# A change to a kernel

A Trainium2 kernel in raw Bass. Each change is traced through the code before it is run; then its result is given, and at the end why.

## The inputs

From the reference program:

~~~python
D_MODEL = 1024
BATCH = 1
SEQ = 512
DEPTH = 1
MIX_WIDTH = D_MODEL
SSM_WIDTH = MIX_WIDTH // 2
SSM_GROUP = 16
SSM_GROUPS = SSM_WIDTH // SSM_GROUP
SSM_STATE = 64
ATTN_WIDTH = MIX_WIDTH - SSM_WIDTH
HEAD_DIM = 64
N_Q_HEADS = ATTN_WIDTH // HEAD_DIM
N_KV_HEADS = 2
Q_PER_KV = N_Q_HEADS // N_KV_HEADS
KV_WIDTH = N_KV_HEADS * HEAD_DIM
IN_WIDTH = SSM_WIDTH + ATTN_WIDTH + 2 * KV_WIDTH
WINDOW = 128
BLOCK = 128
ROPE_DIM = HEAD_DIM // 4
ROPE_THETA = 500000.0
D_FF = -(-8 * D_MODEL // (3 * 256)) * 256
NORM_EPS = 1e-6
DT_MIN = 1e-3
DT_MAX = 1e-1
MASK_VALUE = -1e30
DEPTH_2 = 2
N_MIXERS = 2
N_ATTN_LAYERS = (DEPTH_2 + 1) // 2
N_HGRN_LAYERS = DEPTH_2 // 2
ATTN_HEAD_DIM = 64
ATTN_HEADS = D_MODEL // ATTN_HEAD_DIM
DILATED_PATTERNS = ((128, 1), (512, 4), (2048, 16))
N_GROUPS = len(DILATED_PATTERNS)
ROPE_THETA_2 = 10000.0
HGRN_EXPAND = 128
HGRN_HEADS = D_MODEL // HGRN_EXPAND
HGRN_DK = HGRN_EXPAND
HGRN_DV = D_MODEL // HGRN_HEADS
HGRN_CHUNK = 64
def setup_inputs(seed=0):
    out = dict(first_inputs(seed))
    for name, value in second_inputs(seed + 1).items():
        if name != "x":
            out[name + "_2"] = value
    return out
def setup_inputs(seed=0):
    import zlib
    import numpy as np
    out = dict(_drawn_inputs(seed))
    spreads = {}
    factors = {'ssm_lambda_re': 200.0,
     'b_glu': 5.164,
     'attn_sinks': 7.005,
     'hgrn_norm_g_2': 67.866,
     'lb_logits_2': 8.0,
     'ssm_lambda_im': 35.104,
     'ssm_log_dt': 40.856,
     'ssm_b_re': 48.376,
     'ssm_b_im': 48.768,
     'ssm_c_re': 48.768,
     'ssm_c_im': 48.928}
    for name, (base, spread) in spreads.items():
        noise = np.random.default_rng([zlib.crc32(name.encode()), seed]).standard_normal(out[name].shape)
        drawn = base * np.exp(spread * noise) if base else spread * noise
        out[name] = __import__('jax').numpy.asarray(drawn.astype(out[name].dtype))
    for name, factor in factors.items():
        out[name] = (out[name] * factor).astype(out[name].dtype)
    return out
~~~

## The kernel

This version passes the check below. Parts that the changes do not touch are left out, as marked.

~~~python
from contextlib import ExitStack
import numpy as np
import concourse.bass as bass
from concourse import mybir
P = 128
T = 512
D = 1024
DC = D // P
TB = T // P
CLASSES = 4
assert CLASSES == TB
HALF = 512
# ... lines 13 to 43 left out
        self.before = before
# ... lines 45 to 66 left out
STAGES = plan()
# ... lines 68 to 72 left out
def build(nc, w, x_in, gains_in, lam_in, sink_in, bc_in, c_in, pos_in, iota_in, const_in, freq_in, mask_in, rope2_in,
# ... lines 74 to 82 left out
    XH_AT = WL_AT + 16 * KB
# ... lines 84 to 100 left out
    x_hi = at("x_hi", XH_AT, [DC, T], f32r)
# ... lines 102 to 154 left out
    ident, swap1, ones = (consts[:, n, :] for n in range(3))
    one = consts[:, 2, 0:1]
# ... lines 157 to 167 left out
    eps = extra("eps", [3])
    freq = extra("freq", [1])
    sq = extra("sq", [2, T])
    root = extra("root", [T])
    rstd = extra("rstd", [T])
# ... lines 173 to 198 left out
    acc, acc_sq = tmp[:, 0, :], tmp[:, 1, :]
    m1, m2, m_class = masks[:, 0:256], masks[:, 256:512], masks[:, 512:768]
    def gain(name, c):
        return gains[:, GAIN_AT[name] + c:GAIN_AT[name] + c + 1]
# ... lines 203 to 214 left out
    ps = nc.alloc_psum_tensor("ps", [P, 8, T], f32)
    SUM, MEAN, ROW = 7, 6, 6
    SPREAD_MEAN = 4
    SPREAD = {"pre_mix": SUM, "ssm": 3, "post_mix": 5, "pre_ffn": 4, "post_ffn": 5,
              "var_mix_a": 5, "var_ffn_a": 5, "var_mix_h": 5, "var_ffn_h": 5}
    NTH_SPREAD = {name: k for k, name in enumerate(SPREAD)}
    root4, rstd4, mean4, var4 = (by_token[:, n, :] for n in range(4))
# ... lines 222 to 229 left out
    LN = [(f"{kind}_{part}_{layer}", 8) for layer in "ah" for part in ("mix", "ffn") for kind in ("out", "res")]
    YB = counts([("glu", 4), ("w_out", 8), ("res_mix", 8), ("ffn", 8), ("res_ffn", 8)] + LN)
    HB = counts([("0", FFN1_PARTS[0]), ("1", FFN1_PARTS[1])] +
                [(f"{layer}{n}", FFN2_PART) for layer in "ah" for n in range(2)])
    SUMS = [("pre_mix", 8), ("ssm", 4), ("attn", 0), ("post_mix", 1), ("pre_ffn", 8), ("post_ffn", 1)]
    for part in ("mix_a", "ffn_a"):
        SUMS += [("mean_" + part, 0), ("var_" + part, 8)]
    SUMS += [(f"head{n}", 0) for n in range(HG_HEADS)]
    for part in ("mix_h", "ffn_h"):
        SUMS += [("mean_" + part, 0), ("var_" + part, 8)]
    SB = counts(SUMS)
    SK = {name: k for k, (name, _) in enumerate(SUMS)}
    SK_ROOT = counts([(name, 0 if name.startswith("mean") else 1) for name, _ in SUMS])
    ACCS = [("post_mix", "w_out"), ("post_ffn", "ffn"), ("mean_mix_a", "out_mix_a"), ("mean_ffn_a", "out_ffn_a"),
            ("mean_mix_h", "out_mix_h"), ("mean_ffn_h", "out_ffn_h")]
    ACC = {name: k for k, (name, _) in enumerate(ACCS)}
    MEANS = {name: k for k, (name, _) in enumerate(ACCS[2:])}
    PR = {name: k for k, name in enumerate(
        ["lr", "dt", "z", "k", "f", "e", "two_k", "em1", "mag", "th", "r", "r_turn", "r_hi", "r_lo", "sin", "sin_half",
         "c1", "am1", "ai", "den", "nr", "ni", "fr", "fi", "t0", "t1", "mag2", "mag4"])}
    def sem(name):
        return nc.alloc_semaphore(name)
# ... lines 252 to 257 left out
    xhi_ready = sem("xhi_ready")
    h_made = sem("h_made")
    xlo_ready = sem("xlo_ready")
    y_ready = sem("y_ready")
# ... lines 262 to 267 left out
    sq_ready = sem("sq_ready")
    sq_used = sem("sq_used")
    acc_ready = sem("acc_ready")
    acc_summed = sem("acc_summed")
    folded = sem("folded")
    var4_ready = sem("var4_ready")
# ... lines 274 to 279 stand in the diff
    mean_spread = sem("mean_spread")
    x_ready = [sem("x_ready0"), sem("x_ready1")]
    lam_ready = sem("lam_ready")
# ... lines 283 to 289 stand in the diff
    sines_ready = sem("sines_ready")
    steps_ready = sem("steps_ready")
    rope_begun = sem("rope_begun")
    turns_ready = sem("turns_ready")
    ca_half = sem("ca_half")
# ... lines 295 to 344 left out
    out_done = sem("out_done")
# ... lines 346 to 365 left out
    LO_SPLITS1 = {1: 0, 6: 1, 8: 2, 13: 3}
    GLUS1 = {8: 1, 11: 2, 14: 3}
    NEAR2 = [min(b, 1) + 1 for b in range(TB)]
    def shift_at(st):
# ... lines 370 to 375 stand in the diff
    def widest(st):
        return max(st.body) * st.kc * P
    def next_width(st, c):
        own = c < len(st.body) - 1 or st.trips > 1
        after = [s for s in STAGES.values() if s.before is st] if c == len(st.body) - 1 else []
        return max([widest(st)] * own + [widest(s) for s in after])
# ... lines 382 to 391 left out
    def run(eng, st, body):
        if st.trips == 1:
            body(0, False)
        elif st is LAST:
# ... lines 396 to 401 left out
    with nc.Block() as block:
        @block.sync
        def _(sp):
            def load_x():
                for half in range(2):
                    sp.dma_start(x_raw[:, 4 * half:4 * half + 4, :], x_in[:, 4 * half:4 * half + 4, :]) \
                      .then_inc(x_ready[half], 16)
            def load_small():
                sp.dma_start(freq[:, :], freq_in).then_inc(small_ready, 16)
                sp.dma_start(pos[:, :], pos_in).then_inc(small_ready, 16)
                sp.dma_start(iota[:, :], iota_in).then_inc(small_ready, 16)
                sp.dma_start(bc[:, :, :, :], bc_in).then_inc(small_ready, 16)
                sp.dma_start(c_re[:, :, :], c_in[:, 0]).then_inc(small_ready, 16)
                sp.dma_start(c_im[:, :, :], c_in[:, 1]).then_inc(small_ready, 16)
                sp.dma_start(mask_raw[:, :], mask_in).then_inc(small_ready, 16)
                sp.dma_start(sink[:, :], sink_in).then_inc(small_ready, 16)
            for name, st in STAGES.items():
                def load(i, last, st=st, src=w[name]):
                    for c, tiles in enumerate(st.body):
                        n = st.slab0 + c + len(st.body) * i
                        slot, width = (st.slab0 + c) % 2, tiles * st.kc * P
                        if st.slab0 + c >= 2:
                            sp.wait_ge(wlo_ready, n - 1)
                        row = c + len(st.body) * i
                        part = src[row, :, 0:width] if isinstance(row, int) else \
                            src[ds(row, 1), :, 0:width].rearrange("a p n -> p (a n)")
                        sp.dma_start(raw[:, slot, 0:width], part).then_inc(raw_ready[slot], 16)
# ... lines 429 to 433 left out
                if with_loop:
                    with sp.Fori(0, st.trips) as i:
                        load(i, False)
                else:
                    load(0, False)
                if name == "attn_out":
                    sp.wait_ge(p2_ready, TB * HEAD_PAIRS)
# ... lines 441 to 449 stand in the diff
            for pads in (ab_re, ab_neg, ca_re, ca_im):
                last = pool.memset(pads[:, :, :, :], 0.0)
            last.then_inc(pads_zero, 1)
            pool.wait_ge(mask_ready, 1)
            pool.memset(k_tau[:, :, :, :], 0.0).then_inc(kt_zero, 1)
            def accumulate(name, event):
                for c in range(DC - 1):
                    pool.wait_ge(y_ready, YB[event] + c + 1)
                    last = pool.tensor_tensor(acc_sq if c else acc, y[:, c, :], y[:, c, :], ALU.mult)
                    if c:
                        pool.drain()
                        last = pool.tensor_tensor(acc, acc, acc_sq, ALU.add)
                    if c < DC - 2:
                        pool.drain()
                last.then_inc(acc_ready, 1)
            def send(pa, old):
# ... lines 466 to 468 left out
                pool.sem_inc(sums_sent, 1)
                for b in range(TB):
                    pool.dma_start(far_stat[:, b, :, :], class_stat[32 * b:32 * b + 32, old, :, :, :]).then_inc(far_ready, 16)
            def second_lo(name):
                n0 = STAGES[name].slab0 + 1
                slot, width = n0 % 2, widest(STAGES[name]) if name != "hgrn_in" else SLAB // 2
                pool.wait_ge(wlo_ready, n0)
# ... lines 476 to 483 stand in the diff
            with pool.Fori(0, HEAD_PAIRS // 2 - 1) as i:
                send(2 * i + 1, 1)
# ... lines 486 to 491 stand in the diff
                slot, per = (st.slab0 + c) % 2, st.cum[-1]
                pe.wait_ge(wlo_ready, st.slab0 + c + 1 + len(st.body) * i)
                hi, lo = xs or (x_hi, x_lo)
                for m in range(st.body[c]):
# ... lines 496 to 498 left out
                    elif first(i) and t < 2:
                        bank_read(st, t)
                    elif st.free0 + t >= 2:
# ... lines 502 to 517 left out
            def first_slab(st, xs, ready, before, beside=None, chunks=None):
# ... lines 519 to 521 left out
                hi, lo = xs or (x_hi, x_lo)
# ... lines 523 to 536 left out
            def first_pair(st, ready, before, beside=None):
                pe.wait_ge(whi_ready, st.slab0 + 1)
                for c, k in PAIR_ORDER:
                    slot = (st.slab0 + c) % 2
                    if c == 0:
                        pe.wait_ge(xhi_ready, before + k + 1)
# ... lines 543 to 556 left out
                    for m in range(2):
                        o, a = ps[:, four_banks(st, 2 * c + m), :], (m * DC + k) * P
                        last = pe.matmul(o, w_hi[:, slot, a:a + P], x_lo[:, k, :], start=False, stop=k == DC - 1,
                                         skip_group_check=True)
# ... lines 561 to 601 left out
            def sum_chunk(name, n, c):
                if SK[name] and c == 0:
                    pe.wait_ge(root_ready, SK[name])
                j = SB[name] + c
                pe.wait_ge(sq_ready, j + 1)
                token_sum(SUM, sq[:, j % 2, :], c == 0, c == n - 1).then_inc(sq_used, 1)
            def token_sum(bank, src, start, stop):
                for b in range(TB):
                    last = pe.matmul(ps[:, bank, b:b + 1], src[:, b * P:(b + 1) * P], one, start=start and b == 0, stop=stop,
                                     skip_group_check=True)
                return last
            def spread(bank, column):
                for b in range(TB):
                    last = pe.transpose(ps[:, bank, b * P:(b + 1) * P], column[:, b:b + 1].to_broadcast([P, P]), ident)
                return last
# ... lines 617 to 633 stand in the diff
                token_sum(SUM, acc, True, False)
                pe.wait_ge(sq_ready, SB[name] + 1)
                token_sum(SUM, sq[:, SB[name] % 2, :], False, True).then_inc(sq_used, 1)
                spread_rstd(name)
            def turn_input(part):
                j, n = divmod(part, 2)
                if part == 0:
# ... lines 641 to 685 left out
            def input_sum(c):
                if c == 0:
                    pe.wait_ge(consts_ready, 16)
                pe.wait_ge(sq_ready, c + 1)
                token_sum(SUM, x_square[:, c, :], c == 0, c == DC - 1).then_inc(sq_used, 1)
# ... lines 691 to 710 left out
            def ssm_direct(i):
                for tau in range(STEP):
                    pe.matmul(ps[:, Y_BANKS[i], P * tau:T], k_tau[:, i, tau, :],
                              u[:, i, 0:STEP - tau, :].rearrange("p l c -> p (l c)"), start=tau == 0, stop=False,
                              skip_group_check=True)
# ... lines 716 to 802 left out
            def ssm_sum(chunks):
                for c in chunks:
                    if c == 0:
                        pe.wait_ge(tile_free["dve"], glu_st.free0 + 6)
                    pe.wait_ge(sq_ready, SB["ssm"] + c + 1)
                    token_sum(SSM_SUM, sq1[:, c, :], c == 0, c == 3).then_inc(sq_used, 1)
# ... lines 809 to 837 left out
            for c in range(4):
                for b in range(TB):
                    last = pe.transpose(ps[:, 4 + c, b * P:(b + 1) * P], o1_tok[:, b, c * P:(c + 1) * P], ident)
                last.then_inc(o1t_done, 1)
# ... lines 842 to 852 stand in the diff
                    dense("gate_up0", "gate_up", beside=beside_pair)
                else:
                    dense("gate_up1")
                dense(f"down{n}", None, (hid_hi, hid_lo), HB[str(n)])
# ... lines 857 to 979 left out
            def dense_normed(name, part, layer, xs=None, hid=None, operand=None, begun=0):
                st, mean, var = STAGES[name], f"mean_{part}_{layer}", f"var_{part}_{layer}"
                out, nth = YB[f"out_{part}_{layer}"], MEANS[mean]
# ... lines 983 to 988 left out
                for t in range(4 if paired else st.body[0], DC):
# ... lines 990 to 993 left out
                    elif m == 0 or paired and t == 5:
# ... lines 995 to 1000 left out
                    for k in range(st.kc):
                        if (t, k) == shift_point:
                            pe.wait_ge(root_ready, SK[mean])
                            pe.wait_ge(y_ready, out + 1)
                            pe.matmul(ps[:, SUM, :], ones, y[:, 0, :], start=True, stop=True).then_inc(acc_summed, 1)
                        if (t, k) == fold_at(st):
                            pe.wait_ge(root_ready, SK[mean] + 1)
                            pe.wait_ge(folded, nth + 1)
                            token_sum(MEAN, acc, True, False)
                            token_sum(SUM, acc_sq, True, False)
                        a = (m * st.kc + k) * P
                        pe.matmul(o, w_lo[:, slot, a:a + P], hi[:, k, :], start=k == 0, stop=False, skip_group_check=True)
                        pe.matmul(o, w_hi[:, slot, a:a + P], lo[:, k, :], start=False, stop=False, skip_group_check=True)
                        last = pe.matmul(o, w_hi[:, slot, a:a + P], hi[:, k, :], start=False, stop=k == st.kc - 1,
                                         skip_group_check=True)
                    last.then_inc(tile_done, 1)
                if paired:
                    pe.wait_ge(y_ready, out + DC - 1)
                    token_sum(MEAN, y[:, DC - 2, :], False, False)
                    j = SB[var] + DC - 2
                    pe.wait_ge(sq_ready, j + 1)
                    token_sum(SUM, sq[:, j % 2, :], False, False).then_inc(sq_used, 1)
                pe.wait_ge(y_ready, out + DC)
                token_sum(MEAN, y[:, DC - 1, :], False, True).then_inc(mean_ready, 1)
                j = SB[var] + DC - 1
                pe.wait_ge(sq_ready, j + 1)
                token_sum(SUM, sq[:, j % 2, :], False, True).then_inc(sq_used, 1)
                pe.wait_ge(mean4_ready, nth + 1)
                spread(SPREAD_MEAN, mean4).then_inc(mean_spread, 1)
                spread_rstd(var)
            def norm_and_ffn(layer, proj, up, down):
                dense_normed(proj, "mix", layer, operand=proj, begun=DC - 1, xs=(xo_hi, xo_lo) if layer == "h" else None)
                dense(f"{up}0", up)
                dense(f"{down}0", None, (hid_hi, hid_lo), HB[f"{layer}0"])
                dense(f"{up}1")
                dense_normed(f"{down}1", "ffn", layer, xs=(hid_hi, hid_lo), hid=HB[f"{layer}1"])
            norm_and_ffn("a", "attn_out", "up_a", "down_a")
            st = STAGES["hgrn_in"]
            O_BANK = SUM
            def hgrn_tile(hd, par, j, chunks):
# ... lines 1041 to 1048 left out
                for k in chunks:
                    a = (m * DC + k) * P
                    pe.matmul(o, w_lo[:, slot, a:a + P], x_hi[:, k, :], start=k == 0, stop=False)
                    pe.matmul(o, w_hi[:, slot, a:a + P], x_lo[:, k, :], start=False, stop=False)
                    last = pe.matmul(o, w_hi[:, slot, a:a + P], x_hi[:, k, :], start=False, stop=k == DC - 1)
                if DC - 1 in chunks:
                    last.then_inc(tile_done, 1)
            def step(hd, par, project, attend):
# ... lines 1057 to 1081 left out
                if attend:
# ... lines 1083 to 1096 left out
                    for b in range(TB):
                        sl = slice(b * P, (b + 1) * P)
                        pe.matmul(ps[:, O_BANK, sl], tmp[:, 3, sl], v_htok[:, b, :], start=b == 0, stop=False,
                                  skip_group_check=True)
# ... lines 1101 to 1121 left out
            def first_triple():
                pe.wait_ge(whi_ready, st.slab0 + 1)
                for c, k in TRIPLE_ORDER:
                    slot, js = (st.slab0 + c) % 2, (0, 1) if c == 0 else (2,)
                    if c == 0:
                        pe.wait_ge(xhi_ready, XB["hgrn_in"] + k + 1)
# ... lines 1128 to 1141 left out
                    for j in js:
                        o, a = ps[:, four_banks(st, j), :], (j % 2 * DC + k) * P
                        last = pe.matmul(o, w_hi[:, slot, a:a + P], x_lo[:, k, :], start=False, stop=k == DC - 1,
                                         skip_group_check=True)
# ... lines 1146 to 1163 left out
        def _(act):
# ... lines 1165 to 1167 left out
            def split_hi(st, c, i, unready=False):
# ... lines 1169 to 1174 left out
                act.activation(w_hi[:, slot, 0:width], raw[:, slot, 0:width], ACT.Copy).then_inc(whi_ready, 1)
            def part_hi(event, c, src, scale=1.0):
                act.activation(chunk(x_hi, c), src, ACT.Copy, scale=scale).then_inc(xhi_ready, 1)
            def square(name, c, src):
                j = SB[name] + c
                if j >= 2:
                    act.wait_ge(sq_used, j - 1)
                act.activation(sq[:, j % 2, :], src, ACT.Square).then_inc(sq_ready, 1)
# ... lines 1183 to 1198 left out
            for c in range(DC):
                act.activation(x_square[:, c, :], x_raw[:, c, :], ACT.Square).then_inc(sq_ready, 1)
# ... lines 1201 to 1213 left out
            act.drain()
            act.activation(tmp[:, 0, :], tmp[:, 1, :], ACT.Copy, bias=ROUND, scale=float(1 / TWO_PI))
            act.drain()
            act.activation(tmp[:, 0, :], tmp[:, 0, :], ACT.Copy, bias=-ROUND).then_inc(turns_ready, 1)
# ... lines 1218 to 1222 left out
            act.activation(ident_b[:, :], ident, ACT.Copy).then_inc(mask_ready, 1)
            def sin_cos(co, si, angle, unit):
                act.activation(co, angle, ACT.Abs, scale=unit)
                act.activation(si, angle, ACT.Sin, scale=unit)
                act.drain()
# ... lines 1228 to 1233 left out
            for j in range(STEP):
                for n, sign in enumerate((1.0, -1.0)):
                    act.wait_ge(lw_done, 2 * j + n + 1)
                    act.activation(lw[:, n, STEP - 1 - j, :, :].rearrange("p a c -> p (a c)"), ps[:, 2 + n, :],
                                   ACT.Copy, scale=sign).then_inc(lw_ready, 1)
# ... lines 1239 to 1254 left out
            for i in range(4):
                if i == 2:
                    act.wait_ge(vt1_done, 1)
                    act.activation(v1_tok[:, :, :].rearrange("p a c -> p (a c)"), ps[:, 2, :], ACT.Copy).then_inc(vt1_ready, 1)
# ... lines 1259 to 1262 left out
                act.drain()
                part_hi("w_glu", i, glu_in(i))
            st = STAGES["w_glu"]
            def gate(c, i):
# ... lines 1267 to 1271 left out
                act.drain()
                act.activation(tmp[:, c, :], tmp[:, c, :], ACT.Copy, bias=0.5, scale=0.5).then_inc(gate_ready, 1)
            def ssm_square(c):
                act.wait_ge(y_ready, YB["glu"] + c + 1)
                act.activation(sq1[:, c, :], y[:, c, :], ACT.Square).then_inc(sq_ready, 1)
            act.activation(half_glu, gains[:, GAIN_AT["b_glu"] + 4:GAIN_AT["b_glu"] + 8], ACT.Copy, scale=0.5)
            act.drain()
# ... lines 1279 to 1294 left out
            def row_square(b):
                act.wait_ge(o1_ready, 13 + b)
                act.drain()
# ... lines 1298 to 1302 left out
            act.wait_ge(sq_used, SB["ssm"] + 4)
            act.wait_ge(rstd_ready, SK_ROOT["ssm"])
            act.activation(root4, ps[:, SSM_SUM, 0:TB], ACT.Sqrt, bias=eps[:, 0:1], scale=1.0 / HALF).then_inc(root_ready, 1)
            row_square(3)
            act.drain()
            act.wait_ge(rstd_ready, SK_ROOT["attn"])
            act.wait_ge(rstd_spread, NTH_SPREAD["ssm"] + 1)
            act.activation(root4, mean4, ACT.Sqrt, bias=eps[:, 0:1], scale=1.0 / HALF).then_inc(root_ready, 1)
# ... lines 1311 to 1314 left out
            for c in range(4):
                act.wait_ge(o1t_done, c + 1)
                part_hi("w_out", 4 + c, ps[:, 4 + c, :], gain("g_attn", c))
# ... lines 1318 to 1335 left out
            act.wait_ge(y_ready, YB["w_out"] + DC)
            square("post_mix", 0, y[:, DC - 1, :])
            take_root("post_mix", 1, D)
            split_hi(STAGES["gate_up0"], 0, 0)
            for c in range(DC):
# ... lines 1341 to 1351 stand in the diff
                    act.wait_ge(gate_scaled, HB[str(n)] + k + 1)
                    act.activation(tmp[:, 2, :], tmp[:, 0, :], ACT.Silu).then_inc(silu_ready, 1)
                    act.wait_ge(hid_pre, HB[str(n)] + k + 1)
                    if n:
                        act.wait_ge(tile_done, st.tile0)
                    act.activation(chunk(hid_hi, k), tmp[:, 3, :], ACT.Copy).then_inc(hid_half, 1)
                rest(f"gate_up{n}", gated)
                rest(f"down{n}")
            act.wait_ge(y_ready, YB["ffn"] + DC)
            square("post_ffn", 0, y[:, DC - 1, :])
            take_root("post_ffn", 1, D)
            st = STAGES["attn_in"]
            split_hi(st, 0, 0)
            for c in range(DC):
                act.wait_ge(y_ready, YB["res_ffn"] + c + 1)
# ... lines 1367 to 1369 left out
            def attention(p, sub, i, project, attend):
                old, pa = 1 - sub, p - 1
                for j in range(10):
                    if first(p) and j == 0:
                        split_hi(st, 1, 0)
                    if project and j <= 8 and j % 2 == 0 and not (first(p) and j <= 2):
# ... lines 1376 to 1379 left out
                        act.activation(w_hi[:, n0 % 2, :], raw[:, n0 % 2, :], ACT.Copy).then_inc(whi_ready, 1)
# ... lines 1381 to 1386 left out
                    if attend and j in (1, 3, 5, 7):
# ... lines 1388 to 1390 left out
                        for hh in range(2):
                            act.activation(p2[:, hh, 0:near * P], ps[:, 2 + hh, 0:near * P], ACT.Exp,
                                           bias=near_max[:, old, hh, b:b + 1], scale=0.125,
                                           accum_out=near_sum[:, old, hh, b:b + 1])
                            last = act.activation(p2[:, hh, near * P:(near + 2) * P], ps[:, 2 + hh, 2 * P:4 * P], ACT.Exp,
                                                  bias=class_stat[:, old, b, hh, 0:1], scale=0.125,
# ... lines 1397 to 1424 left out
            def value_out(p, sub, t):
                act.wait_ge(vt2_done, 3 * p + t // 3 + 1)
                act.activation(v_tok[:, sub, t // 3, :, :].rearrange("p a c -> p (a c)"), ps[:, 7, :],
                               ACT.Copy).then_inc(vtok_ready, 1)
            def mix_weights(nth):
                act.wait_ge(mix_half, nth)
# ... lines 1431 to 1442 left out
            def hidden(key):
                def body(st, c, i):
                    for m in range(2):
# ... lines 1446 to 1450 left out
                        act.drain()
                        act.activation(chunk(hid_hi, k), tmp[:, t % 2, :], ACT.Square).then_inc(hid_half, 1)
                return body
            def flat_trips(st, body):
                paired = st.name in OUT_PAIRED
                if paired:
# ... lines 1457 to 1459 left out
                    for half, done in enumerate((half_hi, whi_ready)):
                        cols = slice(SLAB // 2 * half, SLAB // 2 * half + SLAB // 2)
                        act.activation(w_hi[:, slot, cols], raw[:, slot, cols], ACT.Copy).then_inc(done, 1)
# ... lines 1463 to 1469 left out
            def normed_out(name, layer, part):
                st, var, out = STAGES[name], f"var_{part}_{layer}", YB[f"out_{part}_{layer}"]
                nth = MEANS[f"mean_{part}_{layer}"]
                shift, _ = shift_at(st)
                def body(c, i):
                    for m in range(st.body[c]):
                        t = st.cum[c] + m + st.cum[-1] * i
                        if t == shift:
                            act.wait_ge(acc_summed, nth + 1)
                            act.activation(root[:, :], ps[:, SUM, :], ACT.Copy, scale=1.0 / P).then_inc(root_ready, 1)
                        if t >= shift:
                            for d in range(shift + 1) if t == shift else (t,):
                                act.wait_ge(y_ready, out + max(d, shift) + 1)
                                square(var, d, y[:, d, :])
# ... lines 1484 to 1498 stand in the diff
                normed(layer, "mix", n, up)
                rest(f"{up}0", hidden(f"{layer}0"))
                rest(f"{down}0")
                rest(f"{up}1", hidden(f"{layer}1"))
# ... lines 1503 to 1509 stand in the diff
                slot, width = (st.slab0 + c) % 2, SLAB // 2 if n == 0 else SLAB
                act.wait_ge(raw_ready[slot], 16 * ((st.slab0 + c) // 2 + 1 + 2 * i))
                act.wait_ge(tile_done, st.tile0 + 3 * hd + 2 * n)
                act.activation(w_hi[:, slot, 0:width], raw[:, slot, 0:width], ACT.Copy).then_inc(whi_ready, 1)
# ... lines 1514 to 1520 left out
            def step(hd, par, i, project, attend):
# ... lines 1522 to 1529 left out
                if attend:
                    act.wait_ge(ht_done, a + 1)
                    act.activation(k_tok[:, :, :].rearrange("p a c -> p (a c)"), ps[:, 3, :], ACT.Copy)
                    act.activation(v_htok[:, :, :].rearrange("p a c -> p (a c)"), ps[:, 4, :], ACT.Copy) \
# ... lines 1534 to 1549 left out
                if project:
                    act.wait_ge(tile_done, st.tile0 + 3 * hd + 3)
                    act.activation(hg_v[:, par, :], banks[2], ACT.Copy).then_inc(tile_free["act"], 1)
                if attend:
                    act.drain()
                    act.wait_ge(rstd_ready, SK_ROOT["head0"] + a)
                    act.activation(root4, mean4, ACT.Sqrt, bias=eps[:, 0:1], scale=1.0 / P).then_inc(root_ready, 1)
            def head_hi(hd):
                act.wait_ge(oht_done, hd + 1)
                act.activation(chunk(xo_hi, hd), ps[:, 5, :], ACT.Copy, scale=gains[:, ds(GAIN_AT["g_hgrn"] + hd, 1)]) \
                   .then_inc(xhi_ready, 1)
# ... lines 1561 to 1570 left out
        def _(dve):
            tt, ts, stt, settle = dve.tensor_tensor, dve.tensor_scalar, dve.scalar_tensor_tensor, dve.drain
# ... lines 1573 to 1585 left out
            def part_lo(event, c, src):
                dve.wait_ge(xhi_ready, XB[event] + c + 1)
                tt(chunk(x_lo, c), src, chunk(x_hi, c).bitcast(f32), ALU.subtract).then_inc(xlo_ready, 1)
            def part_lo_gain(event, c, src, scale):
                dve.wait_ge(xhi_ready, XB[event] + c + 1)
                stt(x_lo[:, c, :], src, scale, x_hi[:, c, :].bitcast(f32), ALU.mult, ALU.subtract).then_inc(xlo_ready, 1)
            def invert(name):
                dve.wait_ge(root_ready, SK[name] + 1)
                dve.reciprocal(rstd4, root4).then_inc(rstd_ready, 1)
                dve.wait_ge(rstd_spread, NTH_SPREAD[name] + 1)
# ... lines 1596 to 1635 left out
            tt(w_lo[:, 0, :], raw[:, 0, :], w_hi[:, 0, :].bitcast(f32), ALU.subtract).then_inc(wlo_ready, 1)
# ... lines 1637 to 2039 left out
            def weights_end(pair, sub):
# ... lines 2041 to 2048 left out
                for n in range(2):
                    part, inverse = (mix[:, k, :].rearrange("p (h b) -> p h b", h=2).unsqueeze(3).to_broadcast([P, 2, TB, 64])
# ... lines 2051 to 2149 left out
            def normed_out(name, layer, part):
                st, var, nth = STAGES[name], f"var_{part}_{layer}", MEANS[f"mean_{part}_{layer}"]
                shift, _ = shift_at(st)
# ... lines 2153 to 2167 left out
                def fold(c):
                    tt(acc, y[:, 0, :] if c == 1 else acc, y[:, c, :], ALU.add)
                    j = SB[var] + c
                    dve.wait_ge(sq_ready, j + 1)
                    tt(acc_sq, sq[:, (j - 1) % 2, :] if c == 1 else acc_sq, sq[:, j % 2, :], ALU.add) \
                        .then_inc(sq_used, 2 if c == 1 else 1)
                    settle()
                def body(c, i):
                    for m in range(st.body[c]):
# ... lines 2177 to 2186 left out
                        dve.sem_inc(y_ready, 1)
                        if paired and t < 2:
                            third_lo(t)
                        if t == shift - 1:
                            dve.wait_ge(root_ready, SK[f"mean_{part}_{layer}"] + 1)
# ... lines 2192 to 2201 left out
                        if t == last_fold:
                            dve.sem_inc(folded, 1)
# ... lines 2204 to 2214 left out
            def layer_norm(layer, part, n, after):
                name, var, nth = f"mean_{part}_{layer}", f"var_{part}_{layer}", MEANS[f"mean_{part}_{layer}"]
                mean, scale = ps[:, SPREAD_MEAN, :], ps[:, SPREAD[var], :]
                dve.wait_ge(mean_ready, nth + 1)
                ts(mean4, ps[:, MEAN, 0:TB], 1.0 / D, None, ALU.mult).then_inc(mean4_ready, 1)
                settle()
                tt(var4, mean4, mean4, ALU.mult)
                settle()
                dve.wait_ge(sq_used, SB[var] + DC)
                stt(var4, ps[:, SUM, 0:TB], 1.0 / D, var4, ALU.mult, ALU.subtract).then_inc(var4_ready, 1)
                dve.wait_ge(root_ready, SK[var] + 1)
                dve.reciprocal(rstd4, root4).then_inc(rstd_ready, 1)
                dve.wait_ge(mean_spread, nth + 1)
                for c in range(2):
                    tt(y[:, c, :], y[:, c, :], mean, ALU.subtract)
                settle()
                dve.wait_ge(rstd_spread, NTH_SPREAD[var] + 1)
                if not after:
                    last_chunks(mean, scale)
                    return
                for c in range(2):
                    tt(y[:, c, :], y[:, c, :], scale, ALU.mult).then_inc(y_ready, 1)
                settle()
                for c in range(2):
                    ts(h[:, c, :], y[:, c, :], gain(f"ln_{part}_g{n}", c), gain(f"ln_{part}_b{n}", c), ALU.mult, ALU.add)
                    settle()
                    part_lo(after, c, h[:, c, :])
                tt(y[:, 2, :], y[:, 2, :], mean, ALU.subtract)
                settle()
                for c in range(2, DC):
                    tt(y[:, c, :], y[:, c, :], scale, ALU.mult).then_inc(y_ready, 1)
                    if c + 1 < DC:
                        tt(y[:, c + 1, :], y[:, c + 1, :], mean, ALU.subtract)
                    if c > 2:
                        chunk_lo(after, c - 1)
                    settle()
                chunk_lo(after, DC - 1)
            def chunk_lo(after, c):
# ... lines 2253 to 2263 stand in the diff
                rest(f"{up}0", hidden(f"{layer}0"))
                rest(f"{down}0", tiles(residual))
                rest(f"{up}1", hidden(f"{layer}1"))
                normed_out(f"{down}1", layer, "ffn")
                layer_norm(layer, "ffn", n, after)
# ... lines 2269 to 2272 left out
            tt(lbp[:, 2, :], l0, lbp[:, 4, :], ALU.subtract)
            tt(lbp[:, 3, :], l1, lbp[:, 4, :], ALU.subtract).then_inc(lb_half, 1)
# ... lines 2275 to 2285 left out
            def split_next(hd, par, n):
# ... lines 2287 to 2289 left out
                tt(w_lo[:, slot, cols], raw[:, slot, cols], w_hi[:, slot, cols].bitcast(f32), ALU.subtract) \
                    .then_inc(head_half if n == 1 else wlo_ready, 1)
            def head_lo(hd):
                dve.wait_ge(xhi_ready, XB["hgrn_out"] + hd + 1)
                stt(chunk(xo_lo, hd), ps[:, 5, :], gains[:, ds(GAIN_AT["g_hgrn"] + hd, 1)], chunk(xo_hi, hd).bitcast(f32),
                    ALU.mult, ALU.subtract).then_inc(xlo_ready, 1)
            def final(hd):
                return isinstance(hd, int) and hd == HG_HEADS - 1
            def scale_head(a):
                dve.wait_ge(root_ready, SK["head0"] + a + 1)
                dve.reciprocal(rstd4, root4).then_inc(rstd_ready, 1)
                settle()
                tt(hg_tok[:, :, :], ps[:, SUM, :].rearrange("p (b f) -> p b f", b=TB),
                   rstd4.unsqueeze(2).to_broadcast([P, TB, P]), ALU.mult).then_inc(oh_ready, 1)
# ... lines 2304 to 2425 left out
    for layer, name in enumerate(("a", "h")):
# ... lines 2427 to 2434 left out
    for layer in range(2):
# ... lines 2436 to 2469 left out
~~~

## The check

Each version is built for the chip and then run in the instruction-level simulator with its race detector on. The run must end, and the outputs must be finite and agree with the reference within bounds. A version can fail by a data race, a semaphore race, a deadlock, NaN or inf, wrong values, a read of memory that it has not written, or a refusal by the build. The simulator fills memory that was never written with NaN and refuses most reads of bytes that still belong to an earlier tile.

## Change 1, to the kernel above

~~~diff
--- before.py
+++ after.py
@@ -274,6 +274,7 @@
     mean_ready = sem("mean_ready")
     root_ready = sem("root_ready")
     result_ready = sem("result_ready")
+    stats_kept, tail_ready, result4 = sem("stats_kept"), sem("tail_ready"), sem("result4")
     rstd_ready = sem("rstd_ready")
     rstd_spread = sem("rstd_spread")
     mean4_ready = sem("mean4_ready")
@@ -283,7 +284,7 @@
     gains_ready = sem("gains_ready")
     consts_ready = sem("consts_ready")
     small_ready = sem("small_ready")
-    row_ready, row_turned = sem("row_ready"), sem("row_turned")
+    squares_ready, squares_summed = sem("squares_ready"), sem("squares_summed")
     eps_ready = sem("eps_ready")
     mask_ready = sem("mask_ready")
     turn_ready = sem("turn_ready")
@@ -370,6 +371,7 @@
         return (1, 4) if st.body[0] == 1 else (2, 2)
     def fold_at(st):
         return (DC - 1, st.kc - 6 if st.body[0] == 1 else st.kc - 2)
+    LAST_ORDER = (0, 1, 2, 5, 3, 6, 7)
     H_MADE = {"up_a": 0, "hgrn_in": DC - 2, "up_h": 2 * (DC - 2)}
     def joins(p):
         return not (isinstance(p, int) and p < 2)
@@ -441,9 +443,13 @@
                     sp.wait_ge(weights_ready, HEAD_PAIRS - 1)
                     for b in range(TB // 2):
                         sp.dma_start(far_stat[:, b, :, :], class_stat[32 * b:32 * b + 32, 1, :, :, :]).then_inc(last_far[0], 16)
-            for c in range(DC):
-                sp.wait_ge(result_ready, c + 1)
+            for n, c in enumerate(LAST_ORDER[:-1]):
+                sp.wait_ge(result_ready, n + 1)
                 sp.dma_start(out[:, c, :], h[:, c, :]).then_inc(out_done, 16)
+            sp.wait_ge(result4, 1)
+            sp.dma_start(out[:, 4, :], h[:, 4, :]).then_inc(out_done, 16)
+            sp.wait_ge(result_ready, DC - 1)
+            sp.dma_start(out[:, LAST_ORDER[-1], :], h[:, LAST_ORDER[-1], :]).then_inc(out_done, 16)
             sp.wait_ge(out_done, 16 * DC)
         @block.gpsimd
         def _(pool):
@@ -476,8 +482,19 @@
                 pool.wait_ge(whi_ready, n0 + 1)
                 pool.tensor_tensor(w_lo[:, slot, 0:width], raw[:, slot, 0:width], w_hi[:, slot, 0:width].bitcast(f32),
                                    ALU.subtract).then_inc(wlo_ready, 1)
+            def gather_squares(name):
+                j = SB[name]
+                pool.wait_ge(sq_ready, j + 2)
+                pool.tensor_tensor(acc, sq[:, j % 2, :], sq[:, (j + 1) % 2, :], ALU.add).then_inc(sq_used, 2)
+                for c in range(2, DC):
+                    pool.drain()
+                    pool.wait_ge(sq_ready, j + c + 1)
+                    last = pool.tensor_tensor(acc, acc, sq[:, (j + c) % 2, :], ALU.add).then_inc(sq_used, 1)
+                pool.drain()
+                pool.sem_inc(squares_ready, 1)
             accumulate(*ACCS[0])
             second_lo("gate_up0")
+            gather_squares("pre_ffn")
             accumulate(*ACCS[1])
             second_lo("attn_in")
             send(0, 0)
@@ -486,6 +503,13 @@
                 send(2 * i + 2, 0)
             for name in ("up_a0", "hgrn_in", "up_h0"):
                 second_lo(name)
+            pool.wait_ge(stats_kept, 1)
+            for c in range(5, DC):
+                pool.tensor_tensor(y[:, c, :], y[:, c, :], root[:, :], ALU.subtract)
+            pool.drain()
+            pool.wait_ge(stats_kept, 2)
+            for c in range(5, DC):
+                pool.tensor_tensor(y[:, c, :], y[:, c, :], rstd[:, :], ALU.mult).then_inc(tail_ready, 1)
         @block.tensor
         def _(pe):
             def slab(st, c, i, xs=None):
@@ -617,17 +641,10 @@
             def spread_rstd(name):
                 pe.wait_ge(rstd_ready, SK_ROOT[name] + 1)
                 spread(SPREAD[name], rstd4).then_inc(rstd_spread, 1)
-            def row_sum(name, k):
-                if k == 0:
-                    pe.wait_ge(root_ready, SK[name])
-                pe.wait_ge(sq_ready, SB[name] + k + 1)
-                pe.matmul(ps[:, SUM, :], ones, sq[:, (SB[name] + k) % 2, :], start=k == 0, stop=k == DC - 1).then_inc(sq_used, 1)
-            def turn_row(nth):
-                pe.wait_ge(row_ready, nth)
-                for b in range(TB):
-                    last = pe.matmul(ps[:, ROW, b:b + 1], root[0:1, b * P:(b + 1) * P], one[0:1, :], start=b == 0, stop=True,
-                                     skip_group_check=True)
-                last.then_inc(row_turned, 1)
+            def gathered_sum(name):
+                pe.wait_ge(root_ready, SK[name])
+                pe.wait_ge(squares_ready, 1)
+                token_sum(SUM, acc, True, True).then_inc(squares_summed, 1)
             def acc_sum(name):
                 pe.wait_ge(root_ready, SK[name])
                 pe.wait_ge(acc_ready, ACC[name] + 1)
@@ -842,11 +859,9 @@
             dense("w_out", "w_out", begun=2)
             acc_sum("post_mix")
             def beside_pair(c, k):
-                if c == 0:
-                    row_sum("pre_ffn", k)
-                elif k == 4:
-                    turn_row(1)
-                elif k == 6:
+                if (c, k) == (1, 4):
+                    gathered_sum("pre_ffn")
+                if (c, k) == (1, 6):
                     spread_rstd("pre_ffn")
             for n in range(2):
                 if n == 0:
@@ -1341,11 +1356,9 @@
                 act.wait_ge(y_ready, YB["res_mix"] + c + 1)
                 part_hi("gate_up", c, h[:, c, :], gain("g_pre_ffn", c))
                 square("pre_ffn", c, h[:, c, :])
-            act.wait_ge(sq_used, SB["pre_ffn"] + DC)
-            act.activation(root[0:1, :], ps[0:1, SUM, :], ACT.Copy).then_inc(row_ready, 1)
+            act.wait_ge(squares_summed, 1)
+            act.activation(root4, ps[:, SUM, 0:TB], ACT.Sqrt, bias=eps[:, 0:1], scale=1.0 / D).then_inc(root_ready, 1)
             split_hi(STAGES["gate_up0"], 1, 0)
-            act.wait_ge(row_turned, 1)
-            act.activation(root4, ps[:, ROW, 0:TB], ACT.Sqrt, bias=eps[:, 0:1], scale=1.0 / D).then_inc(root_ready, 1)
             for n in range(2):
                 def gated(st, c, i, n=n):
                     k = c + 2 * i
@@ -1484,15 +1497,26 @@
                 flat_trips(st, body)
                 act.wait_ge(var4_ready, nth + 1)
                 act.activation(root4, var4, ACT.Sqrt, bias=eps[:, 1:2], scale=1.0).then_inc(root_ready, 1)
+            def last_normed():
+                var, nth = "var_ffn_h", MEANS["mean_ffn_h"]
+                act.wait_ge(mean_spread, nth + 1)
+                act.activation(root[:, :], ps[:, SPREAD_MEAN, :], ACT.Copy).then_inc(stats_kept, 1)
+                act.wait_ge(rstd_spread, NTH_SPREAD[var] + 1)
+                act.activation(rstd[:, :], ps[:, SPREAD[var], :], ACT.Copy).then_inc(stats_kept, 1)
+                for c in LAST_ORDER:
+                    if c < 5:
+                        act.wait_ge(y_ready, YB["res_ffn_h"] + c + 1)
+                    else:
+                        act.wait_ge(tail_ready, c - 4)
+                    act.activation(h[:, c, :], y[:, c, :], ACT.Identity, scale=gain("ln_ffn_g1", c), bias=gain("ln_ffn_b1", c)) \
+                       .then_inc(result_ready, 1)
             def normed(layer, part, n, after):
                 for c in range(DC):
                     act.wait_ge(y_ready, YB[f"res_{part}_{layer}"] + c + 1)
                     g, b = gain(f"ln_{part}_g{n}", c), gain(f"ln_{part}_b{n}", c)
-                    if after:
-                        act.activation(x_hi[:, c, :], y[:, c, :], ACT.Identity, scale=g, bias=b).then_inc(xhi_ready, 1)
-                    if c > 1 or not after:
-                        act.activation(h[:, c, :], y[:, c, :], ACT.Identity, scale=g, bias=b) \
-                           .then_inc(h_made if after else result_ready, 1)
+                    act.activation(x_hi[:, c, :], y[:, c, :], ACT.Identity, scale=g, bias=b).then_inc(xhi_ready, 1)
+                    if c > 1:
+                        act.activation(h[:, c, :], y[:, c, :], ACT.Identity, scale=g, bias=b).then_inc(h_made, 1)
             def norm_and_ffn(layer, proj, up, down, n, after):
                 normed_out(proj, layer, "mix")
                 split_hi(STAGES[f"{up}0"], 0, 0)
@@ -1503,7 +1527,9 @@
                 normed_out(f"{down}1", layer, "ffn")
                 if after:
                     split_next(0, 0, 0, 0)
-                normed(layer, "ffn", n, after)
+                    normed(layer, "ffn", n, after)
+                else:
+                    last_normed()
             def split_next(hd, par, i, n):
                 st = STAGES["hgrn_in"]
                 c = 2 * par + n + 1
@@ -2253,11 +2279,13 @@
                 dve.wait_ge(h_made, H_MADE[after] + c - 1)
                 part_lo(after, c, h[:, c, :])
             def last_chunks(mean, scale):
-                for c in range(DC):
+                for c in range(5):
                     tt(y[:, c, :], y[:, c, :], scale, ALU.mult).then_inc(y_ready, 1)
-                    if c + 2 < DC:
+                    if c + 2 < 5:
                         tt(y[:, c + 2, :], y[:, c + 2, :], mean, ALU.subtract)
                         settle()
+                settle()
+                ts(h[:, 4, :], y[:, 4, :], gain("ln_ffn_g1", 4), gain("ln_ffn_b1", 4), ALU.mult, ALU.add).then_inc(result4, 1)
             def norm_and_ffn(layer, proj, up, down, n, after):
                 normed_out(proj, layer, "mix")
                 layer_norm(layer, "mix", n, up)
~~~

### Trace

1. The hunks in order.
- Semaphores `stats_kept`, `tail_ready`, `result4` are added; `row_ready`, `row_turned` become `squares_ready`, `squares_summed`.
- `LAST_ORDER = (0, 1, 2, 5, 3, 6, 7)`, seven chunks, chunk 4 absent.
- SP: the stores follow `LAST_ORDER`, and chunk 4 waits on `result4`.
- Pool: `gather_squares` writes `acc` (`tmp[:, 0, :]`) from `sq`, touching `sq_ready`, `sq_used`, `squares_ready`. A tail normalises `y[:, 5:8]` with `root` and `rstd`.
- PE: `row_sum` and `turn_row` give way to `gathered_sum` (bank 7, columns 0:4), called at (1, 4); `spread_rstd` at (1, 6).
- ACT: the pre_ffn root is read from bank `SUM` and moves ahead of `split_hi(gate_up0, 1, 0)`. `last_normed` copies banks 4 and 5 into `root` and `rstd`, then writes `h`.
- DVE: `last_chunks` covers chunks 0 to 4 and writes `h[:, 4, :]`.

2. Counts in `gather_squares`. `SB` runs pre_mix 0, ssm 8, attn 12, post_mix 12, pre_ffn 13, post_ffn 21, so j = 13. `sq_used` is 13 after the post_mix sum.
- Square c=0 (j=13, slot 1) waits `sq_used >= 12`; c=1 (j=14, slot 0) waits for 13.
- Pool waits `sq_ready >= 15`, adds slots 1 and 0, and takes `sq_used` to 15.
- Square c=2 (j=15, slot 1) waits for 14, met only by the jump to 15; c=3 waits for 15.
- Pool c=2 waits `sq_ready >= 16`, reads slot 15 % 2 = 1, `sq_used` 16. Square c=4 (j=17, slot 1) waits for 16.
- Pool c=7 waits for 21, reads slot 0, `sq_used` 21, equal to `SB["post_ffn"]`.

Can PE and Pool increments of `sq_used` mix? Pool's first add follows square j=14, which waited for 13, PE's last increment. The next PE increment follows `sq_ready` 22. Each wait value has one producer.

3. Reuse of `acc`. The earlier reader is `token_sum(SUM, acc, True, False)` in `acc_sum("post_mix")`. The increment to `sq_used` 13 sits on the last matmul of the following `token_sum`, and the Trainium skill ("TensorE: Matmul & The Clock Gate") states that matmuls end in program order. Square j=14 waits for 13 and Pool waits for that square, so the overwrite follows the read. Pool's read-after-write on `acc` has `pool.drain()` before each add and before `sem_inc(squares_ready, 1)`. Later users of `tmp[:, 0, :]`: the gate scaling needs the pre_ffn rstd, which follows `squares_summed`, the end of PE's read of `acc`. The DVE lines that write that gate are left out.

4. `gathered_sum` and the moved root. Bank 7 is written after `root_ready >= SK["pre_ffn"]` = 4, the post_mix root that last read it. `token_sum(SUM, acc, True, True)` sets start on b=0 only; columns 1 to 3 find their bits clear and overwrite. ACT reads `ps[:, SUM, 0:TB]` after `squares_summed >= 1`, with scale 1/D, the same sum over eight chunks. The removed `row_turned` wait guarded only bank 6 and goes with its reader.

5. Does the move ahead of `split_hi` close a cycle? ACT's order is now: squares, `act.wait_ge(squares_summed, 1)`, Sqrt, `split_hi(STAGES["gate_up0"], 1, 0)`. `squares_summed` comes from PE at (c, k) = (1, 4) inside `first_pair`. With `slot = (st.slab0 + c) % 2`, c=1 is the second slab, and its matmuls read `w_hi` of that slot. In the old code ACT waited before the split only on `sq_used` 21, produced at c == 0 points and perhaps late in `PAIR_ORDER`, while the wait on the (1, 4) event, `row_turned`, stood after the split. The order is now reversed.

6. Who makes the second slab's `w_hi`? Let n0 = slab0 + 1 for gate_up0. `split_hi` ends in `.then_inc(whi_ready, 1)`. `first_pair` opens with `whi_ready >= slab0 + 1`, met by `split_hi(gate_up0, 0, 0)`. Pool's `second_lo("gate_up0")` waits `pool.wait_ge(whi_ready, n0 + 1)`, that is slab0 + 2. Every printed increment of `whi_ready` is on ACT. In ACT's printed stream between `split_hi(gate_up0, 0, 0)` and `split_hi(gate_up0, 1, 0)` stand only `part_hi`, `square` and the root. So slab0 + 2 is reached only by `split_hi(gate_up0, 1, 0)`.

7. Pool's order is `accumulate`, `second_lo("gate_up0")`, `gather_squares("pre_ffn")`. Running it:
- Pool stops in `second_lo` at `whi_ready >= slab0 + 2`.
- ACT squares c=0 and c=1, taking `sq_ready` to 15. At c=2 it issues `part_hi`, then `act.wait_ge(sq_used, 14)`.
- `sq_used` is 13. With `row_sum` removed, the only increment to come is the `then_inc(sq_used, 2)` in `gather_squares`, behind `second_lo` on Pool.
- `split_hi(gate_up0, 1, 0)` lies after all eight squares on ACT.

Pool waits for ACT's split, ACT waits for Pool's add. This cycle is met before the one asked about in step 5 and would stand even with the split in its old place. The counts of step 2 are right but are never reached past 13.

8. Test of the cycle against the passing code. There PE's `row_sum` released the `sq` slots at c == 0, needing only the first slab, so ACT reached the split and freed `second_lo`. The `whi_ready` numbering agrees with `slab`'s `wlo_ready >= slab0 + c + 1`: slab n is ready at count n + 1, so `n0 + 1` names the second slab. `split_hi` has an `unready` flag with a left-out body, but both calls here use the default, and the printed last line increments once per call. Step 5's question ends the same way: ACT's wait on `squares_summed` needs `squares_ready`, which Pool posts after `second_lo`, which needs the split placed after that wait.

9. The tail, reached only if the above ran. ACT reads bank 4 after `mean_spread >= nth + 1`, and DVE reads `mean` from bank 4 after the same wait in `tt(y, y, mean, ALU.subtract)`. Nothing orders the two. The Trainium skill ("PSUM — Partial Sum Buffer") states that a ScalarE read and a VectorE read of one bank and quadrant at once collide. Bank 5 has the same pair after `rstd_spread`. That is a possible bank conflict, far later in the run.

10. Remaining tail counts. Pool's operands `y`, `root`, `rstd` are SBUF, and `root` and `rstd` are written under those names by `last_normed` before `stats_kept` 1 and 2. ACT waits `tail_ready >= c - 4`: 1, 2, 3 for chunks 5, 6, 7. `result_ready` reaches 7 = DC − 1; SP stores 0, 1, 2, 5, 3, 6 at counts 1 to 6, chunk 4 after `result4`, chunk 7 at 7, eight stores for `16 * DC`. DVE subtracts the mean for chunks 2, 3, 4 at c = 0, 1, 2 and settles before the `ts`. These add up.

11. Ranking. The cycle of step 7 holds on every schedule and arises in the first feed-forward block: Pool at `whi_ready`, ACT at `sq_used >= 14`. No unordered access was found ahead of it. The PSUM read pairs of step 9 come later and should never execute. The run is forecast to stop in a deadlock.

Verdict before the run: it deadlocks (chance of passing: 2 in 100).

### Result

The version failed with a data race.

~~~text
PsumBankConflict: PSUM bank conflict (core 0): Activation READ(ps) and the earlier DVE READ(ps) both use PSUM bank 4, partitions 0-31, and nothing orders them: the earlier instruction is DVE instruction #2028 and engine Activation is only synchronized with DVE instructions through #2025.
Prior Instruction I-13299 : DVE TensorTensor out=[dt.float32@y_55_set+512:[[4096, 128], [1, 512]]] in=[dt.float32@y_55_set+512:[[4096, 128], [1, 512]], dt.float32@ps_set+2048:[[4096, 128], [1, 512]]] op=AluOpType.subtract 
Current Instruction I-10098 : ACT Activation wait:S[mean_spread]>=4 out=[dt.float32@root_120_set:[[512, 128], [1, 512]]] in=[dt.float32@ps_set+2048:[[4096, 128], [1, 512]], 0, 1, 0] func=ActivationFunctionType.Copy  update:S[stats_kept]++1
~~~

## Trying a fix

Step 9 found it: `last_normed` copies PSUM bank 4 after `mean_spread` reaches 4 while DVE #2028 subtracts from `y[:, 1, :]`; ACT knows DVE only through #2025. Bank 5 has the same slip. DVE should wait for `stats_kept` and read the copies.

~~~diff
--- before.py
+++ after.py
@@ -2241,5 +2241,5 @@
             def layer_norm(layer, part, n, after):
                 name, var, nth = f"mean_{part}_{layer}", f"var_{part}_{layer}", MEANS[f"mean_{part}_{layer}"]
-                mean, scale = ps[:, SPREAD_MEAN, :], ps[:, SPREAD[var], :]
+                mean, scale = (ps[:, SPREAD_MEAN, :], ps[:, SPREAD[var], :]) if after else (root[:, :], rstd[:, :])
                 dve.wait_ge(mean_ready, nth + 1)
                 ts(mean4, ps[:, MEAN, 0:TB], 1.0 / D, None, ALU.mult).then_inc(mean4_ready, 1)
@@ -2252,4 +2252,6 @@
                 dve.reciprocal(rstd4, root4).then_inc(rstd_ready, 1)
                 dve.wait_ge(mean_spread, nth + 1)
+                if not after:
+                    dve.wait_ge(stats_kept, 1)
                 for c in range(2):
                     tt(y[:, c, :], y[:, c, :], mean, ALU.subtract)
@@ -2257,4 +2259,5 @@
                 dve.wait_ge(rstd_spread, NTH_SPREAD[var] + 1)
                 if not after:
+                    dve.wait_ge(stats_kept, 2)
                     last_chunks(mean, scale)
                     return
~~~

ACT becomes the only reader of banks 4 and 5 in the last norm, and DVE shares `root` and `rstd` with Pool as readers only. The reciprocal that feeds the second copy precedes both new waits, so they close no cycle. The main risk is the cycle that step 7 drew over `second_lo` and `gather_squares`: the message comes from the last norm, which suggests the run passed it, but a hidden deadlock is possible. Chance of passing: 66 in 100.

The patched version passed the check.

The pass confirms that the message's conflict is gone, and that the Pool order left in place does not deadlock; the patched version was not run on a chip. By the printed lines the patch cures bank 4 and, untested alone, bank 5. ACT alone reads both spreads there. It gives up the overlap of DVE's first subtractions and multiplications with ACT's copies. The kept `mean_spread` wait is implied by `stats_kept` 1.

## Why change 1 failed

The rule is in the Trainium skill ("PSUM — Partial Sum Buffer"): two engines may not use one bank and quadrant at once, reads against reads included. That page reports status 1004 and wrong data for colliding readers, so a run on the chip could raise that error and return wrong values whenever the reads overlap. In the passing kernel these DVE lines were safe because no printed ACT line read bank 4 or 5 after the last norm's spreads.

The trace in hindsight. Step 9 named the reported pair but called it "a possible bank conflict"; no line orders the two reads on any schedule. The forecast went wrong at step 6: "So slab0 + 2 is reached only by `split_hi(gate_up0, 1, 0)`." That assumed `split_hi(st, c, i)` splits slab c. The lines setting its `slot` and `width` are left out, so the cycle of steps 7 and 8 rested on unseen code and could not be ranked as holding "on every schedule". Printed hints pointed the other way: `next_width(st, c)` looks at the slabs after c, and `split_next` uses `c = 2 * par + n + 1`. Likely `split_hi(gate_up0, 0, 0)` already splits the second slab and frees `second_lo` before the squares. The failing run reached the last layer norm, and the patched version leaves the Pool order alone and passes, so steps 7, 8 and 11 are false on the deadlock. The `sq_used` counts of step 2 recount correctly.

To carry over. When a change adds an access to a PSUM bank and quadrant that another engine also reads or writes, look for an ordering between the two accesses, even when both are reads. A shared wait on the producer orders each behind the producer, but not the two against each other. A wait cycle that turns on left-out lines of a helper ranks below such a fully printed conflict.
